# A change to a kernel

A Trainium2 kernel in raw Bass. Each change is traced through the code before it is run; then its result is given, and at the end why.

## The inputs

From the reference program:

~~~python
D_MODEL = 1024
BATCH = 1
SEQ = 256
DEPTH = 1
DEC_BATCH = 8
DEC_SEQ = 1
PAST_LEN = 1024
PAGE_SIZE = 128
GDN_HEADS = 8
GDN_DK = 128
GDN_DV = 128
CONV_WIDTH = 4
GDN_CHUNK = 64
GDN_QK_W = GDN_HEADS * GDN_DK
GDN_V_W = GDN_HEADS * GDN_DV
CONV_DIM = 2 * GDN_QK_W + GDN_V_W
MLA_HEADS = 8
Q_LORA = 512
KV_LORA = 512
QK_NOPE = 128
QK_ROPE = 64
V_HEAD = 128
MLA_V_W = MLA_HEADS * V_HEAD
ROPE_THETA = 10000.0
Q_BLOCK = 128
ATTN_SCALE = (QK_NOPE + QK_ROPE) ** -0.5
N_EXPERTS = 32
TOP_K = 4
D_EXPERT = 1024
SWIGLU_LIMIT = 7.0
SWIGLU_ALPHA = 1.702
EXPERT_BLOCK = 128
NORM_EPS = 1e-6
IN_SIZES = (CONV_DIM, GDN_V_W, GDN_HEADS, GDN_HEADS, Q_LORA, KV_LORA, QK_ROPE, D_MODEL, D_MODEL)
IN_COLS = CONV_DIM + GDN_V_W + 2 * GDN_HEADS + Q_LORA + KV_LORA + QK_ROPE + 2 * D_MODEL
kernel_name = 'hybrid_gdn_mla_moe_adaln_step'
~~~

## The kernel

This version passes the check below. Parts that the changes do not touch are left out, as marked.

~~~python
from contextlib import ExitStack
import numpy as np
import concourse.bass as bass
from concourse import mybir
F32 = mybir.dt.float32
I32 = mybir.dt.int32
ALU = mybir.AluOpType
ACT = mybir.ActivationFunctionType
AX = mybir.AxisListType.X
AXY = mybir.AxisListType.XY
P = 128
D = 1024
# ... lines 13 to 15 left out
T = NPR + NSA
H = 8
CONVT = 3 * H
RING = 6
SLOTS = RING + 2
# ... lines 21 to 28 left out
NE = 32
# ... lines 30 to 55 left out
C_STR, C_PERM = C_U + P, C_U + 2 * P
# ... lines 57 to 92 left out
def build_program(nc, t):
    ctx = ExitStack()
    with ctx:
# ... lines 96 to 114 left out
        banks = ctx.enter_context(nc.psum_tensor("banks", [P, 8, 512], F32))
        bank = [banks[:, i, :] for i in range(8)]
# ... lines 117 to 120 left out
        before = con[:, C_STR:C_STR + P]
# ... lines 122 to 130 left out
        def cut(reg, at, *shape):
# ... lines 132 to 134 left out
            v = reg[:, at:at + n]
# ... lines 136 to 225 left out
        selT = cut(regA, 2576, T)
# ... lines 227 to 235 left out
        gtok = cut(regA, 2840, 512)
        hg = cut(regA, 3352, 4, P)
        gmn = cut(regA, 3864, 512)
        upc = cut(regA, 4376, 512)
        sgm = cut(regA, 4888, 512)
# ... lines 241 to 244 left out
        actT = cut(regC, 9700, 4, P)
        slots = [r[:, :] for r in ring] + [cut(regC, 3072, CH), low[:, SMALL_AT + S_WSM:SMALL_AT + S_WSM + CH]]
        ytok = cut(regC, 7512, 512)
# ... lines 248 to 265 left out
        slot_in = [sem(f"slot_in{i}") for i in range(SLOTS)]
# ... lines 267 to 294 left out
            return names[name]
        once_steps = {
            "pe_steps": ("ab_made", "cum_ready", "oss_turned", "kpe_ready", "kpe_turned", "qlat_ready", "ltok_ready", "os_ready", "shw_ready", "os_turned", "shl_ready", "logits", "cols", "lg_ready"),
            "act_steps": ("abT_copied", "qk_sig", "v_sig", "x32_ready", "krow_copied", "kpe_copied", "osr_copied", "os_copied", "shrow_copied"),
            "dve_steps": ("upad_zero", "qk_silu", "v_silu", "cum_read", "on_root", "kpe_rot", "shw_biased", "lT_copied", "sdiag_ready", "rsc_ready", "v8_ready", "e1h_ready", "m1_ready", "items_ready"),
            "pool_steps": ("x32_zero",),
        }
        def once(name):
            for line, steps in once_steps.items():
                if name in steps:
                    return stage(line), steps.index(name) + 1
        block = ctx.enter_context(nc.Block())
        used = {}
        for i in range(16):
            used[ada_chunk(i)] = (mod_ready, i + 1)
        for i in range(6):
            used[qkv_chunk(i)] = (proj_ready, 4 * (i + 1))
        for i in range(2):
            used[SSM + i] = (stage(f"ssm_stored{i}"), 16)
        for i in range(2):
            used[ZZ + i] = (stage("z_ready"), 4 * (i + 1))
        used[CQ] = (stage("lat_ready"), 4)
        used[CKV] = (stage("lat_ready"), 8)
        used[UQN] = (stage("q_ready"), 8)
        used[UQR] = (stage("q_ready"), 12)
        used[UK] = (stage("kn_ready"), 8)
        used[UV] = (stage("vt_ready"), 4)
        used[UKT] = once("qlat_ready")
        for b in range(NSA):
            used[kv_chunk(b, 0)] = (stage("st_ready"), b // 4 + 1)
            used[kv_chunk(b, 1)] = (stage("ol_ready"), b // 4 + 1)
        used[UV2] = once("os_ready")
        for i in range(2):
            used[OG + i] = (stage("out_ready"), 4 * (i + 1))
            used[GA + i] = (stage("out_ready"), 8 + 4 * (i + 1))
            used[GB + i] = (stage("out_ready"), 16 + 4 * (i + 1))
            used[OM + i] = (stage("out_ready"), 24 + 4 * (i + 1))
            used[WO + i] = (stage("out_ready"), 32 + 4 * (i + 1))
        arrive = {}
        count = [0] * RING
        for n in range(NCH):
            count[n % RING] += 16 * (PAGES if n in KV_OF else 1)
            arrive[n] = count[n % RING]
        moe_base = count + [0] * (SLOTS - RING)
        def weights(pe, n):
            pe.wait_ge(slot_in[n % RING], arrive[n])
            return ring[n % RING][:, :].rearrange("p (k c) -> p k c", c=512)
        pe_mm = nc.tensor.matmul
        def doubling(c, lv, g):
            return (c * (LEVELS - 1) + lv - 1) * 2 + g + 1
        def updated(c, lv, g, w):
            return c * (4 * (LEVELS - 1) + 2) + 4 * lv + 2 * g + w + 1
        def masked(c, lv, g):
            return (c * (LEVELS - 1) + lv) * 2 + g + 1
        def chunk_k(n, m, k):
            return ring[n % RING][:, k * 512 + m * P:k * 512 + (m + 1) * P]
        moe_read = sem("moe_read")
        gu_ready = sem("gu_ready")
        sel_new = sem("sel_new")
        selg_new = sem("selg_new")
        gathered = sem("gathered")
        gtok_copied = sem("gtok_copied")
        g_turned = sem("g_turned")
        hg_ready = sem("hg_ready")
        selT_turned = sem("selT_turned")
        selT_copied = sem("selT_copied")
        gmin_ready = sem("gmin_ready")
        sig_ready = sem("sig_ready")
        act_ready = sem("act_ready")
        a_turned = sem("a_turned")
        actT_ready = sem("actT_ready")
        ytok_copied = sem("ytok_copied")
        scattered = sem("scattered")
        acc_added = sem("acc_added")
        moe_line = sem("moe_line")
        wgu = t["w_gu"].rearrange("e (p k) n -> e p (k n)", p=P)
        wdn = t["w_dn"].rearrange("e (c p r) n -> e c p (r n)", c=2, p=P)
        SROW = slice(64, 64 + NSA)
        GROW = slice(64, 64 + NSA + 1)
        tok_tiles = ((0, slice(0, P)), (1, slice(0, P)), (2, SROW))
# ... lines 375 to 380 stand in the diff
        LATE_BANKS = (6, 2, 6, 2)
        LAST_BANKS = (0, 2, 4, 0)
        last_order = [q + 4 * y for q in range(4) for y in range(2)]
        def number_of_items(eng):
            eng.wait_ge(*once("items_ready"))
            return eng.value_load(items[0:1, 0:1], min_val=NE, max_val=NJ)
        def moe_loads(sp):
            def load(c, e, s):
                if c < 4:
                    src = wgu[bass.ds(e, 1), :, CH * c:CH * (c + 1)].rearrange("a p n -> p (a n)")
                    sp.dma_start(slots[s], src).then_inc(slot_in[s], 16)
                else:
                    src = wdn[bass.ds(e, 1), c - 4, :, :].rearrange("a p n -> p (a n)")
# ... lines 394 to 400 stand in the diff
                             t["biases"][:, y:y + 1, 2 * HALF:3 * HALF].rearrange("e a n -> e (a n)")).then_inc(stage("rest_in"), 16)
            for u in range(2):
# ... lines 403 to 425 stand in the diff
                    with sp.If(j < K):
                        e = sp.value_load(items[0:1, bass.ds(j + 1, 1)], min_val=0, max_val=NE - 1)
                        for c in range(6):
                            sp.wait_ge(moe_read, j * 6 + (c - 5))
                            load(c, e, c)
        def moe_tensor(pe, more_gates, more_selections, more_products):
            def gather_tile(i, r, first):
                for y in range(2):
                    mm = pe_mm(bank[2][SLOT * y:SLOT * (y + 1), :], lhsT=self_[r, i, :],
                               rhs=h2tok[r, i, 4 * y:4 * y + 4, :].rearrange("p k c -> p (k c)"),
                               start=first, stop=(i == 1), skip_group_check=True)
                return mm
            def gather_prompt():
                for i in range(2):
                    mm = gather_tile(i, slice(0, P), False)
                mm.then_inc(gathered, 1)
            def turn_gathered(first, last):
                for q in range(first, last):
                    mm = pe.transpose(bank[3][:, P * q:P * (q + 1)], gtok[:, P * q:P * (q + 1)], ident)
                return mm
            def scatter(at, homes=SCATTER_BANKS):
                pe.wait_ge(ytok_copied, at(1, 1))
                pe.wait_ge(selT_copied, at(1, 1))
                for q in range(4):
                    b = homes[q]
                    if b in homes[:q]:
                        pe.wait_ge(acc_added, at(4, 2 + homes.index(b)))
                    for y in range(2):
                        r = slice(SLOT * y, SLOT * (y + 1))
                        mm = pe_mm(bank[b + y][:, 0:T], lhsT=ytok[r, P * q:P * (q + 1)], rhs=selT[r, :], start=True, stop=True)
                    mm.then_inc(scattered, 1)
            pe.wait_ge(sel_new, 1)
            gather_tile(2, GROW, True)
            gather_prompt()
            more_gates()
            pe.wait_ge(gtok_copied, 1)
            turn_gathered(0, 4).then_inc(g_turned, 1)
            more_selections()
            def gate_up(at, homes, first=False, late=False):
                pe.wait_ge(hg_ready, at(1, 1))
                for c in range(4):
                    s, landed = homes[c]
                    pe.wait_ge(slot_in[s], landed)
                    for kk in range(2):
                        k = 2 * c + kk
                        weights_k = slots[s][:, 2048 * kk:2048 * (kk + 1)]
                        for x in range(4):
                            mm = pe_mm(bank[x // 2][SLOT * (x % 2):SLOT * (x % 2 + 1), :],
                                       lhsT=hg[:, k % 4, SLOT * (k // 4):SLOT * (k // 4 + 1)],
                                       rhs=weights_k[:, HALF * x:HALF * (x + 1)],
                                       start=(k == 0), stop=False, skip_group_check=True)
                    mm.then_inc(moe_read, 1)
                    if first and c == 0:
                        more_products()
                    if c == (1 if first else 0) and not late:
                        if first:
                            pe.wait_ge(stage("rest_in"), 128)
                            pe.wait_ge(stage("rg_copied"), 1)
                        scatter(at)
                if not late:
                    pe.wait_ge(acc_added, at(4, 5))
                pe.wait_ge(sel_new, at(1, 2))
                for x in range(4):
                    u, y = x // 2, x % 2
                    mm = pe_mm(bank[u][SLOT * y:SLOT * (y + 1), :], lhsT=pick[NE * u:NE * (u + 1), :],
                               rhs=brow[NE * u:NE * (u + 1), HALF * y:HALF * (y + 1)], start=False, stop=True, skip_group_check=True)
                    if y == 1:
                        mm.then_inc(gu_ready, 1)
            def gather_next():
                gather_tile(2, GROW, True)
                gather_prompt()
            def turn_selection(at):
                pe.wait_ge(selg_new, at(1, 1))
                for i in range(2):
                    pe.transpose(bank[6][:, P * i:P * (i + 1)], selg[:, i, :, :].rearrange("p a s -> p (a s)"), ident)
                pe_mm(bank[6][:, NPR:T], lhsT=selg[:, 2, :, :].rearrange("p a s -> p (a s)"),
                      rhs=ident[:, SROW], start=True, stop=True).then_inc(selT_turned, 1)
            def turn_products(at, homes=(4, 2)):
                pe.wait_ge(act_ready, at(1, 1))
                for y in range(2):
                    for q in (2 * y, 2 * y + 1):
                        mm = pe.transpose(bank[homes[y]][:, P * q:P * (q + 1)], act_[:, P * q:P * (q + 1)], ident)
                    mm.then_inc(a_turned, 1)
            def down(at, homes, first, last):
                for m in range(first, last):
                    s, landed = homes[4 + m // 4]
                    if m % 4 == 0:
                        pe.wait_ge(slot_in[s], landed)
                    if m == 0:
                        pe.wait_ge(actT_ready, at(2, 1))
                    if m == 2:
                        pe.wait_ge(actT_ready, at(2, 2))
                    for y in range(2):
                        mm = pe_mm(bank[5][SLOT * y:SLOT * (y + 1), :], lhsT=actT[:, m % 4, SLOT * (m // 4):SLOT * (m // 4 + 1)],
                                   rhs=slots[s][:, D * (m % 4) + HALF * y:D * (m % 4) + HALF * (y + 1)],
                                   start=(m == 0), stop=(m == 7), skip_group_check=True)
                    if m % 4 == 3:
                        mm.then_inc(moe_read, 1)
            def middle(at):
                gather_next()
                turn_selection(at)
                pe.wait_ge(gtok_copied, at(1, 2))
                turn_gathered(0, 2)
                turn_products(at)
                turn_gathered(2, 4).then_inc(g_turned, 1)
            def item(at, homes, first=False):
                gate_up(at, homes, first)
                middle(at)
# ... lines 534 to 571 stand in the diff
                    with pe.If(j < K):
                        further(j)
            pe.wait_ge(ytok_copied, K + 1)
            pe.wait_ge(selT_copied, K + 1)
            for q in range(4):
                if q == 3:
                    pe.wait_ge(stage("x2_ready"), 2)
                for y in range(2):
                    r = slice(SLOT * y, SLOT * (y + 1))
                    mm = pe_mm(bank[LAST_BANKS[q] + y][:, 0:T], lhsT=ytok[r, P * q:P * (q + 1)], rhs=selT[r, :], start=True, stop=True)
                mm.then_inc(scattered, 1)
        def moe_scalar(act):
            A = nc.scalar.activation
            act.wait_ge(gathered, 1)
            A(gtok[:, :], bank[2][:, :], ACT.Copy).then_inc(gtok_copied, 1)
            act.wait_ge(g_turned, 1)
            A(hg[:, :, :], bank[3][:, :].rearrange("p (q s) -> p q s", q=4), ACT.Copy).then_inc(hg_ready, 1)
            def item(j):
                act.wait_ge(gmin_ready, j + 1)
                A(sgm[:, :], gmn[:, :], ACT.Sigmoid, scale=1.702).then_inc(sig_ready, 1)
                act.wait_ge(gathered, j + 2)
                A(gtok[:, :], bank[2][:, :], ACT.Copy).then_inc(gtok_copied, 1)
                act.wait_ge(selT_turned, j + 1)
                A(selT[:, :], bank[6][:, 0:T], ACT.Copy).then_inc(selT_copied, 1)
                for y in range(2):
                    act.wait_ge(a_turned, j * 2 + (y + 1))
                    A(actT[:, 2 * y:2 * y + 2, :], bank[4 - 2 * y][:, 256 * y:256 * (y + 1)].rearrange("p (q s) -> p q s", q=2),
                      ACT.Copy).then_inc(actT_ready, 1)
                act.wait_ge(g_turned, j + 2)
# ... lines 601 to 639 stand in the diff
                    with act.If(j < K):
                        item(j)
        LINKS = 2
        def moe_vector(dve, further_blocks):
            V = nc.vector
            iota = con[:, C_IOTA:C_IOTA + SLOT]
            dve.wait_ge(acc_added, 1)
            def choose(col):
                for i, r in tok_tiles:
                    ins = V.tensor_scalar(self_[r, i, :], iota[r, :], rr[r, i, col], None, ALU.is_equal)
                return ins
            def add(j, homes=SCATTER_BANKS):
                for q in range(4):
                    b = homes[q]
                    dve.wait_ge(scattered, j * 4 + (q + 1))
                    pair = acc[:, q::4, :]
                    V.tensor_tensor(pair, pair, banks[:, b:b + 2, 0:T], ALU.add).then_inc(acc_added, 1)
            choose(slice(0, 1)).then_inc(sel_new, 1)
            further_blocks()
            def item(j, late=False):
                n = [0]
                def after(ins):
                    n[0] += 1
                    ins.then_inc(moe_line, 1)
                    dve.wait_ge(moe_line, j * LINKS + n[0])
                def weigh():
                    dve.wait_ge(selT_copied, j + 1)
                    for i, r in tok_tiles:
                        ins = V.tensor_scalar(selg[r, i, :, :], iota[r, :].unsqueeze(1).to_broadcast([r.stop - r.start, 2, SLOT]),
                                              rr[r, i, bass.ds(j, 1)], gg[r, i, bass.ds(j, 1)], ALU.is_equal, ALU.mult)
                    ins.then_inc(selg_new, 1)
                dve.wait_ge(gathered, j + 1)
                V.tensor_scalar(pick[0:2 * NE, :], ones[0:2 * NE, 0:SLOT], owner[0:2 * NE, bass.ds(j, 1)], None, ALU.mult)
                choose(bass.ds(j + 1, 1)).then_inc(sel_new, 1)
                weigh()
                if not late:
                    add(j)
                dve.wait_ge(gu_ready, j * 2 + 1)
                V.tensor_scalar(gmn[:, :], bank[0][:, :], 7.0, None, ALU.min).then_inc(gmin_ready, 1)
                dve.wait_ge(gu_ready, j * 2 + 2)
                after(V.tensor_scalar(upc[:, :], bank[1][:, :], 7.0, -7.0, ALU.min, ALU.max))
                after(V.scalar_tensor_tensor(upc[:, :], upc[:, :], 1.0, gmn[:, :], ALU.add, ALU.mult))
                dve.wait_ge(sig_ready, j + 1)
                V.tensor_tensor(act_[:, :].rearrange("p (q n) -> p n q", q=4), upc[:, :].rearrange("p (n q) -> p n q", q=4),
                                sgm[:, :].rearrange("p (n q) -> p n q", q=4), ALU.mult).then_inc(act_ready, 1)
# ... lines 685 to 693 stand in the diff
                    with dve.If(j < K):
                        item(j)
            dve.wait_ge(acc_added, K * 4 + 1)
            return K
        ssm_view = [ring[(SSM + i) % RING][:, :].rearrange("p (h b v) -> p h b v", h=4, b=NSA) for i in range(2)]
        @block.sync
        def _(sp):
            sp.dma_start(small[:, 0:S_WSM], t["small"][:, 0:S_WSM]).then_inc(inputs_in, 16)
            sp.dma_start(small[:, S_CT:NSMALL], t["small"][:, S_CT:NSMALL]).then_inc(inputs_in, 16)
            sp.dma_start(xT[:, :, :], t["xT"]).then_inc(inputs_in, 16)
            sp.dma_start(con[:, C_ID:C_FIRST], t["con"][:, C_ID:C_FIRST]).then_inc(inputs_in, 16)
            phys = {}
            def read_pages(samples):
                for b in samples:
                    phys[b] = [sp.value_load(pages_sb[0:1, b * PAGES + i:b * PAGES + i + 1], min_val=0, max_val=NPHYS - 1) for i in range(PAGES)]
            def load_rotary(b):
                if b >= 4:
                    sp.wait_ge(stage("pe_used"), b - 3)
                for i in range(PAGES):
                    sp.dma_start(peT[b % 4][:, P * i:P * i + P], t["peT"][bass.ds(phys[b][i], 1), :, :].rearrange("a p c -> p (a c)")
                                 ).then_inc(stage(f"pe_in{b % 4}"), 16)
            for n in range(NCH):
                if n == QKV + 1:
                    sp.dma_start(small[:, S_WSM:S_CT], t["small"][:, S_WSM:S_CT]).then_inc(stage("y_stored"), 16)
                    sp.dma_start(con[:, 0:C_ID], t["con"][:, 0:C_ID]).then_inc(stage("rest_in"), 16)
                    sp.dma_start(con[:, C_FIRST:NCONST], t["con"][:, C_FIRST:NCONST]).then_inc(stage("rest_in"), 16)
                    sp.dma_start(samp[:, :, :, :], t["convT"]).then_inc(stage("rest_in"), 16)
                    sp.dma_start(pages_sb[:, :], t["pages"]).then_inc(stage("rest_in"), 16)
                if n == KV_AT[0]:
                    sp.wait_ge(stage("rest_in"), 64)
                    read_pages(range(4))
                elif n == OG + 1:
                    read_pages((4, 5))
                elif n == KV_AT[1]:
                    load_rotary(4)
                    load_rotary(5)
                elif n == GA:
                    read_pages((6, 7))
                elif n == KV_AT[2]:
                    load_rotary(6)
                    load_rotary(7)
                if n >= RING:
                    sp.wait_ge(*used[n - RING])
                    if SSM <= n - RING < SSM + 2:
                        sp.wait_ge(stage("oss_ready"), n - RING - SSM + 1)
                dst = ring[n % RING]
                if n in KV_OF:
                    b, what = KV_OF[n]
                    src = t["kvT"] if what == 0 else t["kv"]
                    if n == KV_AT[0]:
                        sp.wait_ge(stage("oss_ready"), 2)
                        sp.wait_ge(stage("ssmp_stored"), 16)
                    for i in range(PAGES):
                        sp.dma_start(dst[:, 512 * i:512 * i + 512], src[bass.ds(phys[b][i], 1), :, :].rearrange("a p c -> p (a c)")
                                     ).then_inc(slot_in[n % RING], 16)
                    if what == 0 and b < 4:
                        load_rotary(b)
                elif n == UQR:
                    sp.dma_start(dst[:, 0:2048], t["wpre"][wp_index(n), :, 0:2048]).then_inc(slot_in[n % RING], 16)
                elif SSM <= n < SSM + 2:
                    sp.dma_start(dst[:, :], t["ssm"][n - SSM, :, :]).then_inc(slot_in[n % RING], 16)
                else:
                    sp.dma_start(dst[:, :], t["wpre"][wp_index(source(n)), :, :]).then_inc(slot_in[n % RING], 16)
            moe_loads(sp)
            sp.wait_ge(h_ready, 2)
            for first, last in ((0, 4), (4, 7), (7, KD)):
                sp.wait_ge(stage("modulated"), MIX_STEPS + last)
                sp.dma_start(t["o_y"][:, first:last, :], yout[:, first:last, :]).then_inc(stage("y_stored"), 16)
            sp.wait_ge(stage("y_stored"), 64)
        @block.tensor
        def _(pe):
            pe.wait_ge(inputs_in, 64)
            pe.wait_ge(sq_ready, 1)
            for k in range(KD):
                mm = pe_mm(bank[4][:, 0:T], lhsT=ones, rhs=hT[:, k, :], start=(k == 0), stop=(k == KD - 1))
            mm.then_inc(ss_ready, 1)
            def idle_products(b, n):
                for i in range(n):
                    pe_mm(bank[b][:, 0:T], lhsT=ones, rhs=con[:, 0:T], start=True, stop=True)
            def square_sum(b, k, before):
                pe.wait_ge(sq_ready, before + k + 1)
# ... lines 775 to 783 left out
            def turn_mod(i, b, at=0):
                pe.wait_ge(mod_row, i + 1)
                pe.transpose(bank[b][:, at:at + P], mrow[:, i % 2, :], ident).then_inc(mod_turned, 1)
# ... lines 787 to 1381 left out
            def more_selections():
                for i, (a, b) in enumerate(tiles):
                    pe.transpose(bank[4][0:NE, a:b], sel[0:b - a, i, :], ident[0:b - a, 0:b - a])
                pe_mm(bank[5][0:NE, 0:P], lhsT=sel[:, 0, :], rhs=before, start=True, stop=True)
                pe_mm(bank[5][0:NE, P:NPR], lhsT=sel[:, 0, :], rhs=ones, start=True, stop=False)
                pe_mm(bank[5][0:NE, P:NPR], lhsT=sel[:, 1, :], rhs=before, start=False, stop=True)
                pe_mm(bank[5][0:NE, NPR:T], lhsT=sel[:, 0, :], rhs=ones[:, 0:NSA], start=True, stop=False)
                pe_mm(bank[5][0:NE, NPR:T], lhsT=sel[:, 1, :], rhs=ones[:, 0:NSA], start=False, stop=False)
                pe_mm(bank[5][0:NE, NPR:T], lhsT=last, rhs=before[0:NSA, 0:NSA], start=False, stop=True).then_inc(stage("route"), 1)
                pe.wait_ge(stage("blocks"), 1)
                pe_mm(bank[7][0:NE, 1:2], lhsT=before[0:NE, 0:NE], rhs=cntc[0:NE, 0:1], start=True, stop=True)
                pe_mm(bank[7][0:1, 2:3], lhsT=cntc[0:NE, 0:1], rhs=ones[0:NE, 0:1], start=True, stop=True).then_inc(stage("route"), 1)
            def more_products():
# ... lines 1395 to 1400 left out
                pe.wait_ge(selT_copied, 1)
# ... lines 1402 to 1412 left out
        def _(act):
# ... lines 1414 to 1421 left out
            def modulate_prompt(half):
                act.wait_ge(stage("normed"), 9 + 4 * half)
                for k in (4 * half, 4 * half + 1):
                    A(hT[:, k, 0:NPR], hT[:, k, 0:NPR], ACT.Identity, scale=modA[:, k, 0:1], bias=mod[:, k, 0:1]).then_inc(stage("modulated"), 1)
            def root(out, sums, scale):
                return A(out, sums, ACT.Sqrt, scale=scale, bias=con[:, C_EPS:C_EPS + 1])
# ... lines 1428 to 1441 left out
            def sample_sigmoid(part):
                act.wait_ge(stage("conv_s"), part + 1)
                r = QK_V[part]
                A(smt[:, 1, r, :], smt[:, 0, r, :], ACT.Sigmoid).then_inc(once(("qk_sig", "v_sig")[part])[0], 1)
            act.wait_ge(stage("rest_in"), 64)
            for m in range(CONVT + 1):
# ... lines 1448 to 1457 left out
                if m >= 1:
# ... lines 1459 to 1461 left out
                    A(sigb[:, (m - 1) % 2, 0:NPR], qkvT[:, m - 1, 0:NPR], ACT.Sigmoid).then_inc(sig_done, 1)
# ... lines 1463 to 1466 left out
                if m == 3:
                    act.wait_ge(stage("ab_copied"), 1)
                    A(beta_tok[:, :, :], gsc[:, 0, :, :], ACT.Sigmoid).then_inc(ab_act, 1)
# ... lines 1470 to 1474 left out
                if m == 2 * H + 4:
                    act.wait_ge(l2ss, 2)
                    A(rsb[:, 0, :], bank[5][:, 0:T], ACT.Sqrt, scale=1.0, bias=con[:, C_EPS:C_EPS + 1]).then_inc(root_ready, 1)
# ... lines 1478 to 1481 left out
            link(A(gsc[:, 2, :, :], gsc[:, 2, :, :], ACT.Exp, scale=-1.0))
# ... lines 1483 to 1488 left out
            def decay(n):
                for i in range(decays[0], decays[0] + n):
# ... lines 1491 to 1495 left out
                    ins = A(S, S, ACT.Copy, scale=egB[:, i:i + 1])
# ... lines 1497 to 1504 left out
            def scaled_copy(out, b, columns):
                for i in range(4):
                    s = slice(i * P, (i + 1) * P)
                    ins = A(out[:, s], bank[b][:, s], ACT.Copy, scale=columns[:, i:i + 1])
# ... lines 1509 to 1514 left out
            for c in range(2):
                for g in range(2):
                    b0 = 4 - 4 * g
                    act.wait_ge(stage("gd_prod"), 4 * c + 2 * g + 1)
                    for i in range(4):
                        s = slice(i * P, (i + 1) * P)
                        ins = A(LTm[:, g, s], bank[b0][:, s], ACT.Relu, scale=-1.0, bias=gcol[:, 0, 4 * g + i:4 * g + i + 1])
                    link(ins)
                    A(Aqk[:, g, :], LTm[:, g, :], ACT.Exp, scale=-1.0).then_inc(stage("dec_done"), 1)
# ... lines 1524 to 1567 left out
            def gate_z(first, last):
                for m in range(first, last):
                    act.wait_ge(stage("z_ready"), m + 1)
                    A(zs[:, m, :], bank[7 - m % 2][:, 0:T], ACT.Sigmoid).then_inc(stage("z_sig"), 1)
# ... lines 1572 to 1578 left out
            A(ors[:, :], bank[3][:, 0:T], ACT.Sqrt, scale=1.0 / P, bias=con[:, C_EPS:C_EPS + 1]).then_inc(root_ready, 1)
# ... lines 1580 to 1616 left out
            for h in range(H + 1):
# ... lines 1618 to 1623 left out
                if h < H:
# ... lines 1625 to 1628 left out
                    A(mp[h % 2][:, 0:P], msc[h % 2][:, 0:P], ACT.Exp, bias=st[:, 2:3], scale=SCALE, accum_out=st[:, 4:5])
                    A(mp[h % 2][:, P:384], msc[h % 2][:, P:384], ACT.Exp, bias=st[:, 3:4], scale=SCALE, accum_out=st[:, 5:6]).then_inc(stage("pa_exp"), 1)
# ... lines 1631 to 1646 left out
            def evacuate(first, last):
                for m in range(first, last):
# ... lines 1649 to 1652 left out
                    elif m < 16:
                        if m >= 10:
                            act.wait_ge(stage("gated"), m - 9)
                        A(gsig[:, m % 2, :], b, ACT.Sigmoid).then_inc(stage("gate_sig"), 1)
                    else:
                        A(gB[:, m - 16, :], b, ACT.Sigmoid).then_inc(stage("gate_sig"), 1)
            for q in range(2):
                act.wait_ge(stage("s_max"), q + 1)
                st = sstat[:, q, :]
                A(ps_[q][:, 1024:1032], ps_[q][:, 1024:1032], ACT.Exp, bias=st[:, 2:3], scale=SCALE, accum_out=st[:, 4:5])
                A(ps_[q][:, 0:1024].rearrange("p (y s) -> p y s", y=2), banks[:, 0:2, :], ACT.Exp, bias=st[:, 2:3], scale=SCALE,
# ... lines 1664 to 1694 left out
            for n, (i, y, b, r, scale) in enumerate(((0, 0, 0, slice(0, P), 0), (1, 0, 1, slice(0, P), 1), (0, 1, 2, slice(0, P), 0),
                                                     (1, 1, 3, slice(0, P), 1), (2, 0, 4, GROW, 3), (2, 1, 7, GROW, 3))):
                act.wait_ge(stage("h2_turned"), n + 1)
                A(h2tok[r, i, :, 64 * y:64 * y + 64], bank[b][r, :].rearrange("p (x k) -> p k x", k=KD), ACT.Copy,
                  scale=rsc[r, scale:scale + 1]).then_inc(stage("h2_copied"), 1)
# ... lines 1700 to 1717 left out
        def _(dve):
# ... lines 1719 to 1748 left out
            def mod_bias(i, b, at=0):
                dve.wait_ge(mod_turned, i + 1)
                c = 4 * MOD_AT[i]
                V.tensor_tensor(mod[:, c:c + 4, :], bank[b][:, at:at + P].rearrange("p (m c) -> p m c", c=32)[:, :, 0:9],
# ... lines 1753 to 2048 left out
            link(V.scalar_tensor_tensor(rankm, ident, -FAR, before, ALU.mult, ALU.add))
# ... lines 2050 to 2053 left out
            V.memset(ytok[:, :], 0.0).then_inc(ytok_copied, 1)
# ... lines 2055 to 2103 left out
            link(V.memset(selT[:, :], 0.0))
# ... lines 2105 to 2109 left out
            def further_blocks():
# ... lines 2111 to 2124 left out
                link(V.tensor_copy(selT[0:NE, :], bank[6][0:NE, 0:T]))
                V.tensor_copy(selT[SLOT:SLOT + NE, :], bank[6][SLOT:SLOT + NE, 0:T]).then_inc(selT_copied, 1)
# ... lines 2127 to 2191 left out
        def _(pool):
# ... lines 2193 to 2210 left out
            nc.gpsimd.memset(acc[:, :, :], 0.0).then_inc(acc_added, 1)
# ... lines 2212 to 2332 left out
~~~

## The check

Each version is built for the chip and then run in the instruction-level simulator with its race detector on. The run must end, and the outputs must be finite and agree with the reference within bounds. A version can fail by a data race, a semaphore race, a deadlock, NaN or inf, wrong values, a read of memory that it has not written, or a refusal by the build. The simulator fills memory that was never written with NaN and refuses most reads of bytes that still belong to an earlier tile.

## Change 1, to the kernel above

~~~diff
--- before.py
+++ after.py
@@ -375,6 +375,13 @@
         HALF = D // 2
         GROUP = 4
         GROUPS = (NE - 4) // GROUP
+        def chunk_at(n):
+            j, c = (n + 2) // 6, (n + 2) % 6
+            if n < 4:
+                return 0, n
+            if n >= 6 * NE - 2:
+                return NE - 1, n - 6 * NE + 6
+            return (j, c) if c < 4 else (j - 1, c)
         ROUNDS = 6 * NE // SLOTS
         assert SLOTS * ROUNDS == 6 * NE and 6 * GROUP % SLOTS == 0 and GROUP * GROUPS == NE - 4
         SCATTER_BANKS = (6, 2, 4, 6)
@@ -394,7 +401,7 @@
                     sp.dma_start(slots[s], src).then_inc(slot_in[s], 16)
             for c in range(RING):
                 sp.wait_ge(*used[NCH - RING + c])
-                load(c, 0, c)
+                load(chunk_at(c)[1], chunk_at(c)[0], c)
             sp.wait_ge(ytok_copied, 1)
             for y in range(2):
                 sp.dma_start(ytok[SLOT * y:SLOT * y + NE, :],
@@ -403,23 +410,19 @@
                 sp.dma_start(brow[NE * u:NE * (u + 1), :].rearrange("e (h n) -> e h n", h=2),
                              t["biases"][:, :, HALF * u:HALF * (u + 1)]).then_inc(stage("rest_in"), 16)
             sp.wait_ge(ss_ready, 2)
-            load(0, 1, RING)
+            load(chunk_at(RING)[1], 1, RING)
             sp.wait_ge(stage("h2_turned"), 6)
-            load(1, 1, RING + 1)
-            for c in range(2, 6):
-                sp.wait_ge(moe_read, c - 1)
-                load(c, 1, (6 + c) % SLOTS)
+            load(chunk_at(RING + 1)[1], 1, RING + 1)
+            for n in range(SLOTS, 22):
+                sp.wait_ge(moe_read, n - SLOTS + 1)
+                load(chunk_at(n)[1], chunk_at(n)[0], n % SLOTS)
             with sp.Fori(0, GROUPS) as g:
-                for r in range(GROUP):
-                    for c in range(6):
-                        sp.wait_ge(moe_read, g * (6 * GROUP) + (6 * (2 + r) + c - SLOTS + 1))
-                        load(c, g * GROUP + (2 + r), (6 * (2 + r) + c) % SLOTS)
-            n = 6 * (NE - 2)
-            for j, cs in ((NE - 2, range(4)), (NE - 1, range(4)), (NE - 2, (4, 5)), (NE - 1, (4, 5))):
-                for c in cs:
-                    sp.wait_ge(moe_read, n - SLOTS + 1)
-                    load(c, j, n % SLOTS)
-                    n += 1
+                for n in range(22, 22 + 6 * GROUP):
+                    sp.wait_ge(moe_read, g * (6 * GROUP) + (n - SLOTS + 1))
+                    load(chunk_at(n)[1], g * GROUP + chunk_at(n)[0], n % SLOTS)
+            for n in range(6 * NE - 2, 6 * NE):
+                sp.wait_ge(moe_read, n - SLOTS + 1)
+                load(chunk_at(n)[1], NE - 1, n % SLOTS)
             K = number_of_items(sp)
             with sp.If(K > NE):
                 with sp.Fori(NE, NJ) as j:
@@ -534,38 +537,36 @@
                 down(at, homes, 0, 8)
             def homes_of(places):
                 return [(i % SLOTS, moe_base[i % SLOTS] + 16 * (i // SLOTS + 1)) for i in places]
-            def last_two():
-                j = NE - 2
-                n = 6 * j
-                one, two = (lambda m, a: m * j + a), (lambda m, a: m * (j + 1) + a)
-                homes = homes_of((n, n + 1, n + 2, n + 3, n + 8, n + 9)), homes_of((n + 4, n + 5, n + 6, n + 7, n + 10, n + 11))
-                gate_up(one, homes[0])
-                middle(one)
-                gate_up(two, homes[1], late=True)
-                down(one, homes[0], 0, 8)
-                turn_products(two, (4, 0))
-                scatter(two, LATE_BANKS)
-                down(two, homes[1], 0, 4)
-                pe.wait_ge(acc_added, two(4, 5))
-                turn_selection(two)
+            def step(at, before, homes, down_homes):
+                gate_up(at, homes, late=True)
                 gather_next()
-                pe.wait_ge(gtok_copied, two(1, 2))
+                down(before, down_homes, 0, 4)
+                pe.wait_ge(gtok_copied, at(1, 2))
                 turn_gathered(0, 4).then_inc(g_turned, 1)
-                down(two, homes[1], 4, 8)
+                down(before, down_homes, 4, 8)
+                turn_products(at, (4, 4))
+                scatter(at, LATE_BANKS)
+                pe.wait_ge(acc_added, at(4, 5))
+                turn_selection(at)
             def fixed(j):
-                item(lambda m, a: m * j + a, homes_of(range(6 * j, 6 * j + 6)), j == 0)
+                n = 6 * j - 2
+                step(lambda m, a: m * j + a, lambda m, a: m * (j - 1) + a, homes_of(range(n, n + 4)), [None] * 4 + homes_of((n + 4, n + 5)))
             def grouped(g, r):
-                n = range(6 * (2 + r), 6 * (2 + r) + 6)
-                item(lambda m, a: g * (GROUP * m) + (m * (2 + r) + a),
-                     [(i % SLOTS, g * (16 * 6 * GROUP // SLOTS) + (moe_base[i % SLOTS] + 16 * (i // SLOTS + 1))) for i in n])
+                n = 6 * r - 2
+                def homes_in_group(places):
+                    return [(i % SLOTS, g * (16 * 6 * GROUP // SLOTS) + (moe_base[i % SLOTS] + 16 * (i // SLOTS + 1))) for i in places]
+                step(lambda m, a: g * (GROUP * m) + (m * r + a), lambda m, a: g * (GROUP * m) + (m * (r - 1) + a),
+                     homes_in_group(range(n, n + 4)), [None] * 4 + homes_in_group((n + 4, n + 5)))
             def further(j):
                 item(lambda m, a: j * m + a, [(c, j * 16 + (moe_base[c] + 16 * (ROUNDS - NE + 1))) for c in range(6)])
-            fixed(0)
-            fixed(1)
+            gate_up(lambda m, a: a, homes_of(range(4)), True)
+            middle(lambda m, a: a)
+            for j in range(1, 4):
+                fixed(j)
             with pe.Fori(0, GROUPS) as g:
-                for r in range(GROUP):
+                for r in range(4, 4 + GROUP):
                     grouped(g, r)
-            last_two()
+            down(lambda m, a: m * (NE - 1) + a, [None] * 4 + homes_of((6 * NE - 2, 6 * NE - 1)), 0, 8)
             K = number_of_items(pe)
             with pe.If(K > NE):
                 with pe.Fori(NE, NJ) as j:
@@ -601,39 +602,37 @@
                 A(hg[:, :, :], bank[3][:, :].rearrange("p (q s) -> p q s", q=4), ACT.Copy).then_inc(hg_ready, 1)
                 act.wait_ge(moe_read, j * 6 + 6)
                 A(ytok[:, :], bank[5][:, :], ACT.Copy).then_inc(ytok_copied, 1)
-            def last_two():
-                j = NE - 2
+            def step(j):
                 act.wait_ge(gmin_ready, j + 1)
                 A(sgm[:, :], gmn[:, :], ACT.Sigmoid, scale=1.702).then_inc(sig_ready, 1)
                 act.wait_ge(gathered, j + 2)
                 A(gtok[:, :], bank[2][:, :], ACT.Copy).then_inc(gtok_copied, 1)
+                act.wait_ge(g_turned, j + 2)
+                A(hg[:, :, :], bank[3][:, :].rearrange("p (q s) -> p q s", q=4), ACT.Copy).then_inc(hg_ready, 1)
+                act.wait_ge(moe_read, j * 6 + 4)
+                A(ytok[:, :], bank[5][:, :], ACT.Copy).then_inc(ytok_copied, 1)
+                act.wait_ge(a_turned, j * 2 + 2)
+                for y in range(2):
+                    A(actT[:, 2 * y:2 * y + 2, :], bank[4][:, 256 * y:256 * (y + 1)].rearrange("p (q s) -> p q s", q=2),
+                      ACT.Copy).then_inc(actT_ready, 1)
                 act.wait_ge(selT_turned, j + 1)
                 A(selT[:, :], bank[6][:, 0:T], ACT.Copy).then_inc(selT_copied, 1)
-                for y in range(2):
-                    act.wait_ge(a_turned, j * 2 + (y + 1))
-                    A(actT[:, 2 * y:2 * y + 2, :], bank[4 - 2 * y][:, 256 * y:256 * (y + 1)].rearrange("p (q s) -> p q s", q=2),
-                      ACT.Copy).then_inc(actT_ready, 1)
-                act.wait_ge(g_turned, j + 2)
-                A(hg[:, :, :], bank[3][:, :].rearrange("p (q s) -> p q s", q=4), ACT.Copy).then_inc(hg_ready, 1)
-                act.wait_ge(gmin_ready, j + 2)
-                A(sgm[:, :], gmn[:, :], ACT.Sigmoid, scale=1.702).then_inc(sig_ready, 1)
-                act.wait_ge(moe_read, 6 * NE - 2)
-                A(ytok[:, :], bank[5][:, :], ACT.Copy).then_inc(ytok_copied, 1)
-                for y in range(2):
-                    act.wait_ge(a_turned, (j + 1) * 2 + (y + 1))
-                    A(actT[:, 2 * y:2 * y + 2, :], bank[4 - 4 * y][:, 256 * y:256 * (y + 1)].rearrange("p (q s) -> p q s", q=2),
-                      ACT.Copy).then_inc(actT_ready, 1)
-                act.wait_ge(selT_turned, j + 2)
-                A(selT[:, :], bank[6][:, 0:T], ACT.Copy).then_inc(selT_copied, 1)
-                act.wait_ge(gathered, j + 3)
-                A(gtok[:, :], bank[2][:, :], ACT.Copy).then_inc(gtok_copied, 1)
-                act.wait_ge(g_turned, j + 3)
-                A(hg[:, :, :], bank[3][:, :].rearrange("p (q s) -> p q s", q=4), ACT.Copy).then_inc(hg_ready, 1)
-                act.wait_ge(moe_read, 6 * NE)
-                A(ytok[:, :], bank[5][:, :], ACT.Copy).then_inc(ytok_copied, 1)
-            with act.Fori(0, NE - 2) as j:
-                item(j)
-            last_two()
+            act.wait_ge(gmin_ready, 1)
+            A(sgm[:, :], gmn[:, :], ACT.Sigmoid, scale=1.702).then_inc(sig_ready, 1)
+            act.wait_ge(gathered, 2)
+            A(gtok[:, :], bank[2][:, :], ACT.Copy).then_inc(gtok_copied, 1)
+            act.wait_ge(selT_turned, 1)
+            A(selT[:, :], bank[6][:, 0:T], ACT.Copy).then_inc(selT_copied, 1)
+            for y in range(2):
+                act.wait_ge(a_turned, y + 1)
+                A(actT[:, 2 * y:2 * y + 2, :], bank[4 - 2 * y][:, 256 * y:256 * (y + 1)].rearrange("p (q s) -> p q s", q=2),
+                  ACT.Copy).then_inc(actT_ready, 1)
+            act.wait_ge(g_turned, 2)
+            A(hg[:, :, :], bank[3][:, :].rearrange("p (q s) -> p q s", q=4), ACT.Copy).then_inc(hg_ready, 1)
+            with act.Fori(1, NE) as j:
+                step(j)
+            act.wait_ge(moe_read, 6 * NE)
+            A(ytok[:, :], bank[5][:, :], ACT.Copy).then_inc(ytok_copied, 1)
             K = number_of_items(act)
             with act.If(K > NE):
                 with act.Fori(NE, NJ) as j:
@@ -685,9 +684,9 @@
                 if late:
                     add(j, LATE_BANKS)
                 assert n[0] == LINKS
-            with dve.Fori(0, NE - 1) as j:
-                item(j)
-            item(NE - 1, True)
+            item(0)
+            with dve.Fori(1, NE) as j:
+                item(j, True)
             K = number_of_items(dve)
             with dve.If(K > NE):
                 with dve.Fori(NE, NJ) as j:
~~~

### Trace

1. Hunks in order.
 - `chunk_at(n)`: maps a place n (0..191) to (expert, chunk).
 - `moe_loads`: slots 0..7 filled in the new order. Waits on `moe_read`, increments `slot_in`.
 - `moe_tensor`: `last_two` removed. `step` added, with `fixed`/`grouped` now made of it. Banks 0..7, `a_turned`, `scattered`, `selT_turned`.
 - `moe_scalar`: a prologue for item 0, `step(j)` for j = 1..31, and a final `ytok` copy.
 - `moe_vector`: `item(0)` early, then `item(j, True)` for 1..31.

2. Does the load order equal the read order? By `chunk_at`: 0..3 → (0,0..3); 4..7 → (1,0..3); 8, 9 → (0,4),(0,5); 10 → (2,0). PE reads `homes_of(range(4))` first. `fixed(1)` has n = 4: gates 4..7, down 8, 9 for `before` = item 0. These match. Middle: `grouped` r = 4 has n = 22, and `chunk_at(22)` = (4,0). At r = 7, n = 40: gates 40..43 = (7,0..3), down 44, 45 = (6,4),(6,5). Loads per group cover 22..45; g = 6 ends at 144+45 = 189 and at expert 24+7 = 31. Places 190, 191 take the `n >= 6 * NE - 2` branch: (31,4),(31,5). The last `down` uses exactly those.

3. Can a slot be overwritten early? Place n waits `moe_read >= n - 7`, which place n-8 supplies as increment number n-7. PE increments four times per `gate_up` and twice per `down`, in place order, so the total is 192. `slot_in` per group: 24 places over 8 slots is 3 per slot, or 48, equal to `16 * 6 * GROUP // SLOTS`. Slot phase: 24 % 8 = 0. `further` at j = 32 loads slot c after `moe_read >= 187 + c`; its last user, place 184+c, needs 185+c. It expects moe_base+16*25. The counts agree.

4. List indices: `gate_up` reads `homes[0..3]`; `down` reads `homes[4 + m // 4]`, and the `[None] * 4` prefix leaves entries 4, 5 real. No None is unpacked.

5. Item 0 to step 1. `middle` puts product transposes in banks 4 and 2, and the ACT prologue copies both. Step 1's `gather_next` overwrites bank 2. Is the `actT` read of bank 2 finished? `gate_up` waited `hg_ready` 2, incremented by the `hg` copy that follows both `actT` copies in ACT's strict FIFO queue. The neighbouring code also marks a run of ACT instructions by its last one (`link(ins)`). The order stands.

6. Step j, banks 0 and 1. DVE item j-1 reads them for `gmn` and `upc`. PE passed `act_ready` j in the previous `turn_products`, and `act_ready` j comes after those reads. `act_ready` also follows `sig_ready`, so `gmn`, `sgm` and `upc` have no early overwrite.

7. `hg`, `gtok`, `pick`. `pick` and `self_` are rewritten by DVE after `gathered` j+1, which PE raises after `gate_up` j-1. PE uses them after `sel_new` j+2, and DVE's increments come to j+2. The `gtok` copy waits `gathered` j+2: 1 initially, 2 after item 0, 3 in step 1. The `hg` copy waits `g_turned` j+2, after PE has finished reading the old `hg`.

8. Bank 5 and `ytok`. `down(before)` in step 1 waits `actT_ready` 1 and 2, which the prologue supplies. Its second half raises `moe_read` to 10, and ACT waits 6+4 = 10. The copy raises `ytok_copied` to 2 (the memset gave 1), and `scatter` waits `at(1, 1)` = 2. Step j's copy overwrites `ytok` only after PE is past scatter j-1. The next `down` overwrites bank 5 after `ytok_copied` was passed. For step 1, bank 5 had item 0's scatter q = 2; `acc_added` 5 was waited there by `gate_up` with `late` False.

9. Bank 4. `turn_products(at, (4, 4))` fills columns 0..255 and then 256..511, while `a_turned` rises by one each. Could ACT read bank 4 during the second half? The removed loop waited `y + 1`; the new `act.wait_ge(a_turned, j * 2 + 2)` stands before both copies, so both writes are done. The `actT` overwrite falls after `down(before)` in PE order. Bank 4's next write comes after the next step's `actT_ready` waits.

10. Scatter on `LATE_BANKS` (6, 2, 6, 2) writes banks 6/7 and 2/3. Bank 3 was just filled by `turn_gathered` and is read by the `hg` copy of the same step. PE does not wait on `hg_ready` here. It waits `ytok_copied` j+1, incremented by an ACT copy queued after the `hg` copy, so that read is past. Bank 2: `gtok_copied` j+2 was waited. Bank 6: the earlier `selT` read is covered by `selT_copied` j+1. Reuse: q = 2 waits `acc_added` 4j+2 and q = 3 waits 4j+3; with 4j+1 before the step these mean the first and second add. Then `at(4, 5)` is waited before `turn_selection` writes bank 6 and before the next gather.

11. Right selection with the right item? Scatter in step j uses `ytok` and `selT` of item j-1. `turn_selection(at)` follows and reads `selg` of item j. DVE `weigh` waits `selT_copied` j+1 (j = 1: 2, from the prologue), so `selg` is not rewritten before its transpose. ACT's `selT` write comes after scatter in PE order.

12. Is there a cycle of waits? In step j DVE posts `sel_new` before `weigh`. `weigh` needs ACT's last copy of step j-1, which needs PE's `turn_selection` j-1, which needs DVE's add j-1, all earlier. ACT order is sigmoid, `gtok`, `hg`, `ytok`, `actT`, `selT`; PE order is gate, gather, half down, turn, half down, products, scatter, selection. DVE posts `act_ready` before its late add, so PE reaches scatter. Each wait looks back. SP's place n needs only n-8 read.

13. Ends. `hg_ready` 1+1+31 = 33; `selT_copied` 33; `ytok_copied` 1+31+1 = 33 = K+1 for K = 32; `acc_added` 1+128. The last `down` waits `actT_ready` 63, 64, against 2+62 = 64. If K > 32, `further(32)` finds `hg_ready` 33, and ACT's `item` waits `moe_read` 198 = 192+6. `moe_line` keeps two links per item. `LAST_BANKS` on bank 3 and bank 5 follow the last `ytok` copy.

14. Operands: the same instruction forms and memories as before; no GpSimd access to PSUM is added. `item(0)` uses a plain integer index, as the removed `item(NE - 1, True)` did. The route code inside `more_products` is partly left out; its place in `gate_up` is unchanged.

15. Weighing: no count, slot or bank is left unordered. The riskiest new access is the step's scatter into bank 3 behind the `hg` copy, closed by `pe.wait_ge(ytok_copied, at(1, 1))`, with ACT's FIFO order behind it. The forecast is a pass.

Verdict before the run: it passes the check (chance of passing: 87 in 100).

### Result

The version passed the check.

## Why change 1 passed

A near version failed with a data race:

~~~text
PsumBankConflict: PSUM bank conflict (core 0): PE WRITE(banks) and the earlier Activation READ(banks) both use PSUM bank 0, partitions 0-31, and nothing orders them: the earlier instruction is Activation instruction #488 and engine PE is only synchronized with Activation instructions through #486.
Prior Instruction I-6883 : ACT Activation wait:S[a_turned]>=R[Activation_tmp_6880] out=[dt.float32@regC_set+9956:[[10240, 128], [1, 256]]] in=[dt.float32@banks_set+256:[[4096, 128], [1, 256]], 0, 1, 0] func=ActivationFunctionType.Copy  update:S[actT_ready]++1
[cut]
~~~

From that version to this one:

~~~diff
--- before.py
+++ after.py
@@ -545,5 +545,5 @@
                 turn_gathered(0, 4).then_inc(g_turned, 1)
                 down(before, down_homes, 4, 8)
-                turn_products(at, (4, 0))
+                turn_products(at, (4, 4))
                 scatter(at, LATE_BANKS)
                 pe.wait_ge(acc_added, at(4, 5))
@@ -612,7 +612,7 @@
                 act.wait_ge(moe_read, j * 6 + 4)
                 A(ytok[:, :], bank[5][:, :], ACT.Copy).then_inc(ytok_copied, 1)
+                act.wait_ge(a_turned, j * 2 + 2)
                 for y in range(2):
-                    act.wait_ge(a_turned, j * 2 + (y + 1))
-                    A(actT[:, 2 * y:2 * y + 2, :], bank[4 - 4 * y][:, 256 * y:256 * (y + 1)].rearrange("p (q s) -> p q s", q=2),
+                    A(actT[:, 2 * y:2 * y + 2, :], bank[4][:, 256 * y:256 * (y + 1)].rearrange("p (q s) -> p q s", q=2),
                       ACT.Copy).then_inc(actT_ready, 1)
                 act.wait_ge(selT_turned, j + 1)
~~~

The easiest place to break is where the second half of the product transposes lands. `step` copies `hg` before `actT`, so the `pe.wait_ge(hg_ready, at(1, 1))` at the head of the next `gate_up` says nothing about the `actT` copies. The first write of that `gate_up` is bank 0.

The near version used `turn_products(at, (4, 0))` and `bank[4 - 4 * y]`. Its message shows this: the prior Activation reads `banks_set+256` into `regC_set+9956`, that is 9700 + 256, the y = 1 copy from bank 0. PE is ordered only through #486, and the copy is #488. #486 is likely the `ytok` copy that `scatter` waits for; the PE write is likely that of the next `gate_up`, since its instruction is cut.

Here `turn_products(at, (4, 4))` keeps both halves in bank 4, which the `gate_up` of a step, called with `late=True`, does not touch. PE writes bank 4 again only after the next `down` (`down(before, down_homes, 0, 4)` in a step, the `down` after the loop for the last one) has waited for `actT_ready` on both halves. Sharing one bank brings a new risk, ACT reading columns 0 to 255 while PE writes 256 to 511. The single `act.wait_ge(a_turned, j * 2 + 2)` before the loop closes it. The PSUM page gives the rule: two engines on one bank and quadrant must be ordered, whatever the columns.

On a chip. No chip run of this version is shown, and a pass in the simulator leaves that open.

The trace in hindsight. The forecast was right. Step 9 decided it: both product halves in bank 4, `a_turned` at j * 2 + 2 before both copies, and the next write of bank 4 behind the `actT_ready` waits. Step 6 adds that DVE's reads of banks 0 and 1 are finished before `gate_up`. Step 5 rightly limits the `hg_ready` argument to item 0, where the `hg` copy does follow the `actT` copies. 

Step 14 rests in part on left-out lines of `more_products`. The pass settles for the simulator the bank 3 order of step 10 and the end counts of step 13. Whether the check's inputs gave K > NE is not printed, so the `further` path of steps 3 and 13 stays unsettled.

To carry over. When a software pipeline reorders copies on one engine, list for each PSUM bank which copy reads it last and check that the next writer's wait is incremented by that copy or a later one, or by another engine's instruction that follows a wait for it. Where two halves share a bank and quadrant and the second write does not wait for the first half's reader, the reader must wait for both writes.
